# A change to a kernel

A Trainium2 kernel in raw Bass. Each change is traced through the code before it is run; then its result is given, and at the end why.

## The inputs

From the reference program:

~~~python
D_MODEL = 1024
BATCH = 1
SEQ = 1024
DEPTH = 2
QBLOCK = 128
WINDOW = 128
EPS = 1e-6
ROPE_THETA = 10000.0
MLA_HEADS = D_MODEL // 128
MLA_Q_RANK = D_MODEL // 4
MLA_KV_RANK = D_MODEL // 8
MLA_NOPE = 64
MLA_ROPE = 32
MLA_V = 64
SWA_HEADS = D_MODEL // 128
SWA_KV_HEADS = SWA_HEADS // 4
SWA_HEAD_DIM = 64
FOX_HEADS = D_MODEL // 64
FOX_HEAD_DIM = 64
FOX_WIDTH = FOX_HEADS * FOX_HEAD_DIM
FORGET_BIAS_INIT = 2.0
EVEN_WIDTH = MLA_HEADS * MLA_V + SWA_HEADS * SWA_HEAD_DIM
EVEN_SPLITS = (MLA_Q_RANK, MLA_KV_RANK, MLA_ROPE, SWA_HEADS * SWA_HEAD_DIM,
               SWA_KV_HEADS * SWA_HEAD_DIM, SWA_KV_HEADS * SWA_HEAD_DIM, EVEN_WIDTH)
ODD_SPLITS = (FOX_WIDTH, FOX_WIDTH, FOX_WIDTH, FOX_HEADS, FOX_WIDTH)
N_EVEN = (DEPTH + 1) // 2
N_ODD = DEPTH // 2
DEPTH_2 = 1
MIX_WIDTH = D_MODEL
MLSTM_WIDTH = D_MODEL // 2
MLSTM_HEADS = 4
MLSTM_HEAD_DIM = MLSTM_WIDTH // MLSTM_HEADS
CHUNK = 64
CONV_WIDTH = 4
POOL_WIDTH = MIX_WIDTH - MLSTM_WIDTH
MEM_LEN = 256
def setup_inputs(seed=0):
    out = dict(first_inputs(seed))
    for name, value in second_inputs(seed + 1).items():
        if name != "x":
            out[name + "_2"] = value
    return out
def setup_inputs(seed=0):
    import zlib
    import numpy as np
    out = dict(_drawn_inputs(seed))
    spreads = {}
    factors = {'e_g_in': 3.056,
     'e_g_q_a': 8.0,
     'e_g_kv_a': 8.0,
     'e_sinks': 36.514,
     'b_i_2': 64.0,
     'head_norm_g_2': 4.912,
     'router_bias_2': 2.912,
     'ln_moe_b_2': 2.853,
     'o_g_in': 8.0,
     'o_b_f': 5.364,
     'pool_scale_2': 3.677}
    for name, (base, spread) in spreads.items():
        noise = np.random.default_rng([zlib.crc32(name.encode()), seed]).standard_normal(out[name].shape)
        drawn = base * np.exp(spread * noise) if base else spread * noise
        out[name] = __import__('jax').numpy.asarray(drawn.astype(out[name].dtype))
    for name, factor in factors.items():
        out[name] = (out[name] * factor).astype(out[name].dtype)
    return out
~~~

## The kernel

This version passes the check below. Parts that the changes do not touch are left out, as marked.

~~~python
from contextlib import ExitStack
import concourse.bass as bass
from concourse import mybir
F32 = mybir.dt.float32
BF16 = mybir.dt.bfloat16
I32 = mybir.dt.int32
U32 = mybir.dt.uint32
ALU = mybir.AluOpType
ACT = mybir.ActivationFunctionType
AXX = mybir.AxisListType.X
MUL, ADD, SUB, MAX, MIN = ALU.mult, ALU.add, ALU.subtract, ALU.max, ALU.min
S = 1024
D = 1024
NT = 8
# ... lines 15 to 42 left out
KW = 256
class Event:
    def __init__(self, sem, base=0):
        self.sem, self.base, self.n = sem, base, 0
# ... lines 47 to 50 left out
    def again(self, n=0):
        at = self.block(n)
        return Event(self.sem, self.base + at)
class Waits:
# ... lines 55 to 60 left out
    def wait_ge(self, event, value):
        if value > self.seen.get(id(event), 0):
            self.eng.wait_ge(event.sem, event.base + value)
            self.seen[id(event)] = value
class Chain:
    def __init__(self, eng, sem):
        self.eng, self.sem, self.n = eng, sem, 0
# ... lines 68 to 72 left out
def program(nc, x, positions, e_g_in, e_w_in, e_g_q_a, e_w_q_up, e_g_kv_a, e_w_kv_up, e_sinks, e_w_out,
# ... lines 74 to 78 left out
    with ctx:
        def event(name):
            return Event(ctx.enter_context(nc.semaphore(name)))
        vec, act, pe, pool, sync = nc.vector, nc.scalar, nc.tensor, nc.gpsimd, nc.sync
# ... lines 83 to 86 left out
        IDX = ctx.enter_context(nc.sbuf_tensor("slots", [128, 32], I32))
        PUT = ctx.enter_context(nc.sbuf_tensor("places", [128, 32], I32))
# ... lines 89 to 92 left out
        x1 = nc.dram_tensor("x1_scratch", (S, D), F32).ap()
        x2 = nc.dram_tensor("x2_scratch", (S, D), F32).ap()
        x3 = nc.dram_tensor("x3_scratch", (S, D), F32).ap()
        x4 = nc.dram_tensor("x4_scratch", (S, D), F32).ap()
        x5 = nc.dram_tensor("x5_scratch", (S, D), F32).ap()
        decay_rows = nc.dram_tensor("decay_scratch", (4, S), F32).ap()
# ... lines 99 to 105 left out
        OT = area(32 * KW).rearrange("p (k s) -> p k s", k=8)
        WR = [area(16 * KW) for _ in range(4)]
        X0 = top[0]
        XB = [area(4 * KW) for _ in range(3)]
# ... lines 110 to 167 left out
        V = Waits(vec)
        C = Waits(act)
        P = Waits(pe)
        G = Waits(pool)
# ... lines 172 to 176 left out
        xn_done, x_turned = event("tile_normed"), event("tile_turned")
# ... lines 178 to 217 left out
        for e in (sq_done, eps_done, pow_done, xn_done, ht_a, ht_v):
# ... lines 219 to 223 left out
        def sp_entry():
            wi = e_w_in[0]
            load(XB[0], x[0][0:128, :], d_x[0])
            load(GN, row(e_g_in[0]), d_ge)
            load(CST, cst[:, 0:C_N], d_c)
            load(XB[1], x[0][128:256, :], d_x[1])
            load_k(wA, wi[:, 0:416], d_w[0])
            load(posi[:, :], positions[0].rearrange("(t p) -> p t", p=128), d_pos)
            load(XB[2], x[0][256:384, :], d_x[2])
# ... lines 233 to 236 left out
            for t in range(3, NT):
                Y.wait_ge(xn_done, t - 2)
                load(XB[t % 3], x[0][128 * t:128 * t + 128, :], d_x[t % 3])
# ... lines 240 to 311 left out
        def pe_entry():
            P.wait_ge(d_c, 16)
            for i in range(NT + 2):
                if i == 1:
                    P.wait_ge(const_done, 3)
                if i < NT:
                    P.wait_ge(xn_done, i + 1)
# ... lines 319 to 339 left out
        def act_entry_squares(t):
            C.wait_ge(d_x[t % 3], 16 * (t // 3 + 1))
            C.wait_ge(x_turned, 2 * t - 2)
            act.activation(XN[t % 2], XB[t % 3], ACT.Square, scale=1.0 / 32.0,
# ... lines 344 to 366 left out
        def dve_entry_norm(t):
            V.wait_ge(pow_done, t + 1)
            vec.scalar_tensor_tensor(XN[t % 2], XB[t % 3], ent[t % 3][:, 2:3], GN, MUL, MUL).then_inc(xn_done.sem, 1)
# ... lines 370 to 508 left out
        pv_done, gr_done, og_done = event("weighted_values"), event("gates_by_sums"), event("gated")
        f_pe, f_a, gate_done = event("filler_projected"), event("filler_out"), event("gate_ready")
        class Pairs:
# ... lines 512 to 544 left out
            def turned(self, eng, key):
# ... lines 546 to 555 left out
        def turned_out(st, eng, i, h):
            t, m = i % 8, i % 4
            for c in range(1 + t // 4):
                key = ("p", i, h, c)
                if st.by_act(key) == (eng is C):
                    w = min(4, t + 1 - 4 * c)
                    st.turned(eng, key)
# ... lines 563 to 596 left out
        def act_pairs(st, exponentials, filler):
            for s in range(st.n + 1):
# ... lines 599 to 604 left out
                if s >= 1:
                    for dst, src in turned_out(st, C, s - 1, 1):
                        act.activation(dst, src, ACT.Copy).then_inc(pt_a.sem, 1)
                    if s % 4 == 0 and st.by_act(("o", s // 4 - 1)):
                        st.turned(C, ("o", s // 4 - 1))
                        C.wait_ge(og_done, st.og + s // 4 - 1)
                        act.activation(st.GRT, bank(5), ACT.Copy).then_inc(pt_a.sem, 1)
        def dve_pairs(st, largest, gate, gate_ready, filler):
            for s in range(st.n + 2):
                if s < st.n:
                    largest(s)
                if 1 <= s <= st.n:
# ... lines 617 to 621 left out
                    if i >= 4:
                        st.turned(V, ("o", i // 4 - 1))
# ... lines 624 to 632 left out
                if 1 <= s <= st.n:
# ... lines 634 to 636 left out
                    if s % 4 == 0 and not st.by_act(("o", s // 4 - 1)):
                        st.turned(V, ("o", s // 4 - 1))
# ... lines 639 to 642 left out
        GE = [XB[2][:, 0:256], XB[2][:, 256:512]]
# ... lines 644 to 649 left out
        GT = [tiled(XB[0], 8), tiled(XB[1], 8)]
# ... lines 651 to 655 left out
        mla = Pairs(4, 10, 8, lambda i, h: PM[(2 * i + h) % 3], mla_turned_weights,
                    tiled(XB[2][:, 512:1024], 4), w1[:, 2560:3072])
# ... lines 658 to 681 left out
        def pe_mla_filler(s):
            q = s // 8 + 1
            if q > 3:
                for unit in SWA_AHEAD.get(s, ()):
# ... lines 686 to 707 left out
        def act_mla_filler(s):
# ... lines 709 to 711 left out
            for unit in SWA_AHEAD.get(s, ()):
# ... lines 713 to 740 left out
        def act_mla_exponentials(s):
            n, a8 = 128 * (s % 8 + 1), at8[s % 6]
            for h in range(2):
                C.wait_ge(mx_done, mla.mx + 2 * s + h + 1)
                if 2 * s + h >= 3:
                    i, h_ = divmod(2 * s + h - 3, 2)
                    mla.turned(C, ("p", i, h_, i % 8 // 4))
# ... lines 748 to 770 left out
        GRS = [tiled(scr(44, 512), 4), tiled(XB[2][:, 512:1024], 4)]
# ... lines 772 to 796 left out
        def pe_swa_unit(unit, b, free):
# ... lines 798 to 803 left out
            elif kind == "v":
                for k in range(NK):
                    m = mm(bank(b)[:, 0:128], HT[:, k, 128 * j:128 * j + 128], w_skv[:, k, 128:256], k == 0, k == 7)
            elif kind == "q":
# ... lines 808 to 815 left out
        def act_swa_unit(unit, b):
# ... lines 817 to 824 left out
            elif kind == "v":
                act.activation(VS[:, j, :], bank(b)[:, 0:128], ACT.Copy, scale=0.5).then_inc(f_a.sem, 1)
            elif kind == "q":
# ... lines 828 to 994 left out
        class Step:
            def __init__(self, sq):
                self.eps, self.pow, self.xn = eps_done.block(NT), pow_done.block(NT), xn_done.block(NT)
# ... lines 998 to 1000 left out
        def load_tile(src, t, st):
            d = d_x[t % 3]
            load(XB[t % 3], src[128 * t:128 * t + 128, :], d)
# ... lines 1004 to 1017 left out
        def act_out_squares(st, i, stored):
# ... lines 1019 to 1022 left out
            act.activation(XN[i % 2], XB[i % 3], ACT.Square, scale=1.0 / 32.0,
                           accum_out=ent[i % 3][:, 0:1]).then_inc(sq_done.sem, 1)
        def dve_out_sum(st, i, xb):
            buf = XB[i % 3]
# ... lines 1027 to 1029 left out
        def dve_out_norm(st, i, gains):
            s, buf = ent[i % 3], XB[i % 3]
# ... lines 1032 to 1035 left out
            vec.scalar_tensor_tensor(XN[i % 2], buf, s[:, 2:3], GN_O, MUL, MUL).then_inc(xn_done.sem, 1)
        xn_half = event("last_tile_half_normed")
        left_by_pool, right_by_pool, right_by_dve = lat_root, lat_normed, lat_out
        class PairStep:
            def __init__(self, sq, w, right, left, temps, made=0):
                self.eps, self.pow, self.xn = eps_done.block(NT), pow_done.block(NT), xn_done.block(NT)
                self.sq = sq_done.block(NT) if sq else None
                self.scaled = None if sq else sq_done.again(NT)
# ... lines 1044 to 1049 left out
                self.made, self.p1_done = lat_proj.again(7 * n), lat_sq.again(n)
                self.passed, self.added = lat_eps.again(5 * n), lat_turned.again(4 * n)
                self.left, self.right_p, self.right_v = left_by_pool.again(n + 1), right_by_pool.again(2), right_by_dve.again(2)
# ... lines 1053 to 1059 left out
        def pe_pair(st, p, i):
# ... lines 1061 to 1065 left out
            if 7 * n + i >= 4:
# ... lines 1067 to 1069 left out
                elif i4 in (4, 6):
# ... lines 1071 to 1076 left out
            elif i == 3:
                P.wait_ge(st.right_v, 1)
                P.wait_ge(st.left, n + 1)
            elif i == 5:
                P.wait_ge(st.right_p, 1)
            elif i == 6:
# ... lines 1083 to 1086 left out
        def pe_pair_turn(st, t):
            P.wait_ge(ht_a, st.a + t)
            P.wait_ge(ht_v, st.v + t)
            whole = (xn_done, st.xn + t + 1)
            halves = st.half is not None and t == NT - 1
            turn_tile(XN[t % 2], x_turned, ready=((xn_half, st.half + 1) if halves else whole, whole))
        def pe_out_pairs(st, names, before, more=None, ahead=None, late={}, begun=0, behind=None, turned=None):
# ... lines 1094 to 1116 left out
            if turned is not None:
                turned()
# ... lines 1119 to 1132 left out
        def act_pairs_rms(st, before, stored, made=0, ahead=None):
# ... lines 1134 to 1147 left out
        def act_pair_scale(st, t, xb):
            x_landed(C, xb, t)
            act.activation(XB[t % 3], XB[t % 3], ACT.Copy, scale=ALPHA).then_inc(st.scaled.sem, 1)
        def act_pairs_ln(st, before, xb, ahead=None, between=None, behind=None):
# ... lines 1152 to 1176 left out
        def dve_pair(st, p, i):
            n = p - st.first
            a, b, zb = XB[2 * p % 3], XB[(2 * p + 1) % 3], st.bank(p, i)
# ... lines 1180 to 1183 left out
            elif i == 2:
# ... lines 1185 to 1187 left out
            elif i == 3:
# ... lines 1189 to 1191 left out
            elif i == 4:
                V.wait_ge(st.added, 4 * n + 3)
                vec.tensor_tensor(a[:, 512:1024], a[:, 512:1024], zb, ADD).then_inc(res_done.sem, 1)
            elif i == 5:
# ... lines 1196 to 1201 left out
        def dve_pairs_rms(st, names, before, xb, gains, made=0):
# ... lines 1203 to 1241 left out
        def pool_pairs(st, names, before, xb, root_of, last=None):
# ... lines 1243 to 1247 left out
            for p in range(st.first, 4):
                n = p - st.first
                a, b = XB[2 * p % 3], XB[(2 * p + 1) % 3]
# ... lines 1251 to 1281 left out
        def pool_ln_root(st, i):
            s = lnst[i % 3]
# ... lines 1284 to 1287 left out
        shares_made, shares_out = angles_done.again(7), sin_done.again(7)
# ... lines 1289 to 1305 left out
        out1_over = over(res_done, xn_done, ht_a, ht_v, x_turned) + out1.over
        def sp_out1():
# ... lines 1308 to 1311 left out
            for t in range(NT):
                Y.wait_ge(res_done, out1.res + t + 1)
                sync.dma_start(x1[128 * t:128 * t + 128, :], XB[t % 3]).then_inc(d_sx[t % 3].sem, 16)
                if t + 3 < NT:
                    Y.wait_ge(xn_done, out1.xn + t + 1)
# ... lines 1317 to 1335 left out
        NLK = tiled(XB[2][:, 0:128], 8)
        ONEF = XB[2][:, 128:192]
        MX = XB[2][:, 192:200]
# ... lines 1339 to 1343 left out
        lc_turned, lc_out = (e.again() for e in (q_proj, q_roped))
        ring_made, ring_a, ring_v = (e.again() for e in (s_done, ex_done, mx_done))
        last_sums, tanh_done = p_turned.again(), pt_a.again()
        quad_made, quad_a, quad_v = lat_proj.again(7 * 15), lat_sq.again(15), lat_eps.again(7 * 15)
        left_made, right_made = lat_root.again(15), lat_normed.again(4)
        kmax_done, kmax_turned, m_known, m_spread = (e.again() for e in (sw_max, sw_turned, sw_added, ws_done))
        st_moved, st_exp, st_sum, st_pv, st_out = (e.again() for e in (pt_v, sw_exp, sw_out, pv_done, og_done))
        vt_turned, vt_a = q_turned.again(), qt_a.again()
        gates_done = sw_gr.again()
# ... lines 1353 to 1467 left out
        def pe_fox_unit(unit, ks=range(8)):
# ... lines 1469 to 1482 left out
        def pe_quad(n, j, part=0, parts=1):
# ... lines 1484 to 1488 left out
            if part == 0:
# ... lines 1490 to 1493 left out
                elif j == 1:
# ... lines 1495 to 1497 left out
                elif j == 2:
                    P.wait_ge(quad_a, n + 1)
                elif j == 3:
                    P.wait_ge(quad_v, 7 * n + 1)
                elif j == 4:
                    P.wait_ge(quad_v, 7 * n + 2)
                    P.wait_ge(right_made, 4)
                elif j == 5:
# ... lines 1506 to 1524 left out
        def dve_quad(n, j):
# ... lines 1526 to 1531 left out
            elif j == 2:
                vec.scalar_tensor_tensor(c11, zb, f, c11, MUL, ADD).then_inc(quad_v.sem, 1)
            elif j == 3:
                V.wait_ge(quad_v, 7 * n + 1)
                vec.scalar_tensor_tensor(c12, zb, f, c21, MUL, ADD).then_inc(quad_v.sem, 1)
            elif j == 4:
# ... lines 1538 to 1540 left out
            elif j == 5:
# ... lines 1542 to 1625 left out
        def pe_fox():
# ... lines 1627 to 1636 left out
            for u in range(FOX_STEPS):
                blocks, quad = fox_blocks(u), u < QUADS
                for c in range(len(blocks) // 4):
# ... lines 1640 to 1642 left out
                    elif quad and u % 2 == 0:
                        pe_quad(u, 1, c, 2)
                    elif quad and c < 3:
# ... lines 1646 to 1803 left out
        def dve_fox():
# ... lines 1805 to 1812 left out
            lf, e, zz = LC[0:16, :], NLC[0:16, :], XB[2][0:16, :]
# ... lines 1814 to 1825 left out
            vec.tensor_scalar(XB[2][:, 0:128], bank(5)[:, 0:128], -1.0, None, MUL).then_inc(lc_out.sem, 1)
# ... lines 1827 to 1892 left out
        out2_over = over(res_done, xn_done, ht_a, ht_v, x_turned) + out2.over
        def sp_out2():
# ... lines 1895 to 1897 left out
            for t in range(NT):
                Y.wait_ge(xn_done, out2.xn + t + 1)
# ... lines 1900 to 1957 left out
        d_small, d_hg = event("mixer_constants_landed"), d_ge.again(16)
        d_rows, d_wb = d_aug[2].again(16), [d.again(32) for d in d_aug[0:2]]
# ... lines 1960 to 2118 left out
        def dve_mix_prepare(h, j):
            if j == 2:
                dve_conv(h, 0, range(4))
            elif j == 4:
                dve_mix_silu(h, 0)
                dve_conv(h, 1, range(2))
            elif j == 5:
                dve_conv(h, 1, range(2, 4))
            elif j == 6:
                dve_mix_silu(h, 1)
            elif j == 7:
# ... lines 2130 to 2364 left out
        def dve_mixer():
# ... lines 2366 to 2376 left out
            for s in range(32 + 3):
# ... lines 2378 to 2392 left out
                elif s < 32:
# ... lines 2394 to 2401 left out
        def pe_pools(s):
            for piece in POOLS.get(s, ()):
# ... lines 2404 to 2417 left out
        def act_pools(s):
            for piece in POOLS.get(s, ()):
# ... lines 2420 to 2434 left out
        def dve_pools(s):
            for piece in POOLS.get(s - 1, ()):
# ... lines 2437 to 2455 left out
        lnst = [stats(18) for _ in range(3)]
# ... lines 2457 to 2464 left out
        def sp_out_ln(st, src, *dst, late=None):
            for t in range(NT):
                if t == NT - 1 and late is not None:
                    late()
                Y.wait_ge(xn_done, st.xn + t + 1)
# ... lines 2470 to 2473 left out
        def dve_layer_norm(st, t, gains, stored, per):
            s, buf, xn = lnst[t % 3], XB[t % 3], XN[t % 2]
# ... lines 2476 to 2482 left out
            if t == NT - 1:
                vec.scalar_tensor_tensor(xn[:, 0:512], xn[:, 0:512], s[:, 15:16], BN_L[:, 0:512], MUL,
                                         ADD).then_inc(xn_half.sem, 1)
                vec.scalar_tensor_tensor(xn[:, 512:1024], xn[:, 512:1024], s[:, 15:16], BN_L[:, 512:1024], MUL,
                                         ADD).then_inc(xn_done.sem, 1)
            else:
                vec.scalar_tensor_tensor(xn, xn, s[:, 15:16], BN_L, MUL, ADD).then_inc(xn_done.sem, 1)
        def dve_pairs_ln(st, names, before, gains, stored, per=16):
# ... lines 2491 to 2494 left out
            for p in range(4):
# ... lines 2496 to 2504 left out
                dve_layer_stats(lnst[2 * p % 3], XB[2 * p % 3])
# ... lines 2506 to 2509 left out
                dve_layer_stats(lnst[(2 * p + 1) % 3], XB[(2 * p + 1) % 3])
# ... lines 2511 to 2519 left out
        out3_over = over(res_done, xn_done, ht_a, ht_v, x_turned) + out3.over
# ... lines 2521 to 2540 left out
        d_mem = d_aug[2].again()
# ... lines 2542 to 2545 left out
        px_turned, px_a, px_v = mem_turned.again(), mem_a.again(), event("cross_out_by_dve")
# ... lines 2547 to 2558 left out
        qx_made, qx_first, qx_passed = lat_proj.again(28), lat_sq.again(4), lat_eps.again(28)
        qx_left, qx_right = lat_root.again(4), lat_normed.again(4)
# ... lines 2561 to 2569 left out
        def pe_cross_quad(n):
            landed(P, f"cross {n // 2}")
            e = XL[n % 2]
            for i in range(7):
# ... lines 2574 to 2585 left out
                elif i == 5:
# ... lines 2587 to 2661 left out
        def pe_cross():
# ... lines 2663 to 2679 left out
            for s in range(NT + 2):
# ... lines 2681 to 2688 left out
                for c in CROSS_VALUES.get(s, ())[:2]:
# ... lines 2690 to 2696 left out
                for c in CROSS_VALUES.get(s, ())[2:]:
# ... lines 2698 to 2731 left out
        def act_cross():
# ... lines 2733 to 2739 left out
            for s in range(NT + 2):
                for c in CROSS_VALUES.get(s, ())[:2]:
# ... lines 2742 to 2754 left out
                for c in CROSS_VALUES.get(s, ())[2:]:
                    act_cross_values(*c)
        def dve_cross():
# ... lines 2758 to 2766 left out
            for s in range(NT + 2):
# ... lines 2768 to 2771 left out
                for c in CROSS_VALUES.get(s, ())[:2]:
# ... lines 2773 to 2786 left out
                for c in CROSS_VALUES.get(s, ())[2:]:
# ... lines 2788 to 2795 left out
        out4_over = over(res_done, xn_done, ht_a, ht_v, x_turned, r_done) + out4.over
# ... lines 2797 to 2799 left out
        d_r = d_aug[3].again()
        WD = [scr(24, 2048), scr(32, 2048)]
        d_d = [d.again() for d in d_aug[0:2]]
# ... lines 2803 to 2808 left out
        def sp_out4():
# ... lines 2810 to 2826 left out
            sp_out_ln(out4, x3, x4, x5, late=first_down)
            load_expert(2)
            load_expert(3)
        def pe_route(t):
# ... lines 2831 to 2833 left out
            elif t == 5:
                pe_route_sum(0, range(4))
            elif t == 6:
# ... lines 2837 to 2839 left out
            elif t == 7:
# ... lines 2841 to 2904 left out
        def dve_route():
# ... lines 2906 to 2911 left out
            for i_ in range(2):
                vs(vec.tensor_scalar(HIC[:, 8 * i_:8 * i_ + 8], CST[:, C_TI:C_TI + 8], CST[:, C_TI:C_TI + 1], -float(S),
# ... lines 2914 to 2999 left out
                    vec.tensor_tensor(tiled(WHERE, 16)[:, :, 0:32], tiled(BLK, 16),
                                      v3(HIC, 1).to_broadcast([128, 16, 32]), MUL).then_inc(r_lo.sem, 1)
            V.wait_ge(r_idx, 1)
            vs(vec.tensor_copy(SLOT_LOW, bank(6)[:, 32:64]))
            vs.done()
            vs(vec.tensor_tensor(WHO, bank(6)[:, 0:32], SLOT_LOW, ADD))
            vs.done()
            vec.tensor_scalar(IDX[:, :], WHO, float(S), None, ADD).then_inc(r_index.sem, 1)
            vs(vec.scalar_tensor_tensor(GSL, WHO, 0.0, KIND, ALU.is_ge, MUL))
            vs.done()
            vec.scalar_tensor_tensor(PUT[:, :], WHO, float(S), GSL, ADD, ADD).then_inc(r_index.sem, 1)
            vs(vec.tensor_tensor(GWt, SCO, CH, MUL))
            vs(vec.tensor_reduce(PRE, bank(7)[:, 128:256].rearrange("p (t c) -> p c t", c=16), AXX, ADD))
            vs.done()
            vs(vec.tensor_reduce(MXC, PRE, AXX, MAX))
            vs.done()
            vec.tensor_scalar(FLG[:, :], MXC, float(LIMIT), None, ALU.is_gt).then_inc(flag_done.sem, 1)
            vs(vec.tensor_reduce(GM, v3(GWt, 16), AXX, ADD))
            vs.done()
            vs(vec.reciprocal(GM, GM))
            vs.done()
            vs(vec.tensor_scalar(GM, GM, 1.0 / ALPHA, None, MUL))
            vs.done()
            vs(vec.tensor_tensor(v3(GWt, 16), v3(GWt, 16), v3(GM, 1).to_broadcast([128, 8, 16]), MUL))
            for i_ in range(2):
                vs(vec.tensor_tensor(v3((TMP, FAR)[i_], 16), v3(SLOT, 16),
                                     v3(D12[:, 8 * i_:8 * i_ + 8], 1).to_broadcast([128, 8, 16]), ALU.is_equal))
            vs.done()
            for i_ in range(2):
                vs(vec.tensor_tensor((TMP, FAR)[i_], (TMP, FAR)[i_], GWt, MUL))
            vs.done()
            for i_ in range(2):
                vs(vec.tensor_reduce(G12[:, 8 * i_:8 * i_ + 8], v3((TMP, FAR)[i_], 16), AXX, ADD))
            vs.done()
        def dve_slot_gates():
            parts = [rb(16) for _ in range(3)]
            left = G12
            for i_ in range(3):
                vs(vec.tensor_copy(parts[i_], left))
                vs.done()
                if i_ < 2:
                    vs(vec.tensor_tensor(G_REST, left, parts[i_], SUB))
                    vs.done()
                    left = G_REST
                vec.tensor_tensor(v3(GATE3, 96)[:, :, 32 * i_:32 * i_ + 32], tiled(BLK, 16),
                                  v3(parts[i_], 1).to_broadcast([128, 16, 32]), MUL).then_inc(r_grow.sem, 1)
            V.wait_ge(r_gs, 1)
            vec.tensor_reduce(GSL, bank(6)[:, 0:96].rearrange("p (i c) -> p c i", c=32), AXX, ADD).then_inc(gs_done.sem, 1)
            V.wait_ge(gs_done, 1)
        GEX = [scr(40, 2 * NS), scr(41.5, 2 * NS)]
        HTs = [scr(43 + 1.5 * i, 2 * NS) for i in range(3)]
        YS = [scr(48, 1024), scr(52, 1024), scr(20, 1024)]
        OTf = [OT[:, k, :] for k in range(8)]
        XG = OTf[0:4]
        XT = [tiled(A[:, 12288 + 2048 * i:12288 + 2048 * i + 8 * NS], 8) for i in range(2)]
        d_xg = [event(f"rows_landed_{i}") for i in range(4)]
        d_put = event("rows_added_to_tokens")
        xg_turned, xt_a, xt_v = event("rows_turned"), event("rows_out_by_act"), event("rows_out_by_dve")
        gu_half, gu_done, ge_exp, ht_done = event("gate_projected"), event("up_projected"), event("gate_tanh"), event("hidden")
        dn_done, ys_a, ys_v = event("down_projected"), event("down_out_by_act"), event("down_out_by_dve")
        g_moe = d_g.block(32)
        def block_of(j):
            e = ORDER[2 * (j // 3)]
            return (2 * e, 2 * e + 1, 2 * (e + 4))[j % 3]
        def column(i):
            e = ORDER[2 * (i // 3)]
            return (2 * e, 2 * (e + 4), 2 * e + 1)[i % 3]
        def gather(j):
            c = block_of(j)
            G.wait_ge(xg_turned, 2 * (j - 3))
            pool.indirect_dma_start(out=XG[j % 4], out_offset=None, in_=x4,
                                    in_offset=bass.IndirectOffsetOnAxis(ap=IDX[:, c:c + 1].bitcast(U32), axis=0),
                                    bounds_check=S - 1, oob_is_err=False
                                    ).then_inc(d_xg[j % 4].sem, 16)
        UNITS = NT + 6
        mean_known, last_sq, last_gain = event("mean_known"), event("last_squares"), event("last_gained")
        n_eps, n_pow, n_xn = eps_done.block(UNITS), pow_done.block(UNITS), xn_done.block(UNITS)
        mean_known.block(UNITS)
        last_sq.block(UNITS)
        d_in = [d.again() for d in (*d_x, *d_sn)] + [event(f"sum_landed_{t}") for t in range(5, NT)]
        d_out = event("output_stored")
        for d_ in d_xg:
            d_.block(96)
        d_base = [d.again() for d in d_xg] + [event(f"last_rows_landed_{i}") for i in range(2)]
        FREE = [[WR[turns[i]][:, 1024 * k:1024 * k + 1024] for k in range(4)] for i in range(3)]
# ... lines 3085 to 3097 stand in the diff
            Y.wait_ge(xn_done, n_xn + t + 1)
            sync.dma_start(out[0][128 * t:128 * t + 128, :], unit(t)).then_inc(d_out.sem, 16)
        def act_unit(u):
# ... lines 3101 to 3108 stand in the diff
            C.wait_ge(last_sq, u)
            act.activation(XB[2], unit(u), ACT.Copy, scale=-1.0 / D, accum_out=a[:, 1:2]).then_inc(mean_known.sem, 1)
            C.wait_ge(mean_known, u + 1)
            act.activation(XB[2], unit(u), ACT.Square, bias=a[:, 1:2], accum_out=a[:, 2:3]).then_inc(last_sq.sem, 1)
        def dve_unit_gain(u):
            a = lnst[u % 3]
# ... lines 3115 to 3131 stand in the diff
                m = vec.scalar_tensor_tensor(z[:, 512 * h:512 * h + 512], bank((2, 6)[i % 2] + h), GSL[:, c:c + 1],
                                             z[:, 512 * h:512 * h + 512], MUL, ADD)
            m.then_inc(ys_v.sem, 1)
        def pool_unit_root(u):
            a = lnst[u % 3]
            G.wait_ge(eps_done, n_eps + u + 1)
# ... lines 3138 to 3146 stand in the diff
                                    bounds_check=S - 1, oob_is_err=False
                                    ).then_inc(d_base[u - NT].sem, 16)
        def pool_unit_put(u):
            c = unit_column(u)
            if u < NT + 3:
                G.wait_ge(d_out, 128)
            else:
# ... lines 3154 to 3160 stand in the diff
            G.wait_ge(ys_a, i + 1)
            G.wait_ge(ys_v, i + 1)
            G.wait_ge(d_put, 48 * (i // 3))
# ... lines 3164 to 3169 stand in the diff
            meet(G, out4_over)
            G.wait_ge(r_index, 1)
            for j in range(4):
                gather(j)
            G.wait_ge(r_index, 2)
            for y in range(7):
                for j in range(3 * y + 4, min(3 * y + 7, 24)):
                    gather(j)
# ... lines 3178 to 3204 stand in the diff
            pool_unit_root(13)
            pool_unit_put(12)
            pool_unit_put(13)
        def sp_moe():
            meet(Y, out4_over)
            for d, n in x4_stored:
                Y.wait_ge(d, n)
            load(XB[0], row(ln_moe_g_2[0]), d_g)
            load(XB[1], row(ln_moe_b_2[0]), d_g)
            for x in range(1, 13):
                Y.wait_ge(gu_done, x)
                load_expert(x + 3)
                Y.wait_ge(dn_done, 3 * ((x - 1) // 2 + 1))
                load_down(x + 1)
            Y.wait_ge(d_put, 288)
            for t in range(5):
                load_unit(t)
            Y.wait_ge(gu_done, 14)
            for t in range(5, NT):
                load_unit(t)
            for t in range(3):
                store_unit(t)
            Y.wait_ge(dn_done, 21)
            load_down(14)
            load_down(15)
            Y.wait_ge(d_put, 336)
            for t in range(3, NT):
                store_unit(t)
        def pe_moe_turn(j):
            P.wait_ge(d_xg[j % 4], 16 * (j // 4 + 1))
            if j != 1:
                P.wait_ge(xt_a, j)
                P.wait_ge(xt_v, j)
            turn_tile(XG[j % 4], xg_turned, turned_bank(j), turned_bank(j) + 1)
        def turned_bank(j):
            return 2 if j == 1 else 4
        def pe_moe_down(x):
# ... lines 3242 to 3248 stand in the diff
                    m = mm(bank((2, 6)[i % 2] + n), HTs[x % 3][:, NS * k:NS * k + 128], wd[:, k, 512 * n:512 * n + 512],
                           k == 0, k == 1)
                if n == 0 and x % 2 == 0 and x < 14:
                    pe_moe_turn(3 * (x // 2) + 4)
# ... lines 3253 to 3259 stand in the diff
                        for side in range(2):
                            m = mm(bank((2, 6)[i % 2] + n)[64 * side:64 * side + 64, :],
                                   HTs[(x - 1 + side) % 3][:, NS * k + 128:NS * k + 192],
                                   tiled(WD[side], 2)[:, k, 512 * n:512 * n + 512], k == 0, k == 1)
                m.then_inc(dn_done.sem, 1)
        def pe_moe():
            meet(P, out4_over)
            P.wait_ge(r_exp, 2)
            P.wait_ge(r_index, 2)
            for j in range(2):
                pe_moe_turn(j)
            for x in range(17):
                y = x // 2
                if x < 16:
                    landed(P, f"expert {x}")
                    P.wait_ge(xt_a, 3 * y + 2 + x % 2)
                    P.wait_ge(xt_v, 3 * y + 2 + x % 2)
                    P.wait_ge(ht_done, x)
                    for m_ in range(4):
                        gb = bank(m_ // 2)[:, NS * (m_ % 2):NS * (m_ % 2) + NS]
                        for k in range(NK):
                            m = mm(gb, wgu[x][:, k, 128 * m_:128 * m_ + 128], XT[x % 2][:, k, :], k == 0, k == 7)
                        if m_ == 1:
                            m.then_inc(gu_half.sem, 1)
                    m.then_inc(gu_done.sem, 1)
                if x == 0:
                    pe_slot_gates()
                    P.wait_ge(gs_done, 1)
                if x < 15:
                    pe_moe_turn(3 * y + 2 + x % 2)
                if x >= 1:
                    pe_moe_down(x - 1)
        def moe_turned(eng, copy, j, k0, src, done):
            y = j // 3
            if j % 3 == 1:
                eng.wait_ge(gu_done, 2 * y)
                for side in range(2):
                    m = copy(XT[side][:, k0:k0 + 4, 128:192], tiled(src, 4)[:, :, 64 * side:64 * side + 64])
            else:
                x = 2 * y + j % 3 // 2
                eng.wait_ge(gu_done, x - 1)
                m = copy(XT[x % 2][:, k0:k0 + 4, 0:128], tiled(src, 4))
            m.then_inc(done.sem, 1)
        def act_moe_turned(j):
            C.wait_ge(xg_turned, 2 * j + 1)
            moe_turned(C, lambda dst, src: act.activation(dst, src, ACT.Copy), j, 0, bank(turned_bank(j)), xt_a)
        def moe_turns(x):
            y = x // 2
            return [j for j in ((3 * y + 3, 3 * y + 4) if x % 2 else (3 * y + 2,)) if j < 24]
        def moe_downs(x):
            y = (x - 1) // 2
            return [] if x < 1 else [3 * y + 1, 3 * y + 2] if (x - 1) % 2 else [3 * y]
        def act_moe():
            meet(C, out4_over)
            C.wait_ge(r_index, 2)
            for j in range(2):
                act_moe_turned(j)
            for x in range(17):
                if x < 16:
                    C.wait_ge(gu_half, x + 1)
                    C.wait_ge(ht_done, x - 1)
                    act.activation(GEX[x % 2], bank(0)[:, 0:2 * NS], ACT.Tanh, scale=0.5).then_inc(ge_exp.sem, 1)
                for u in units_at(x, "gated"):
                    act_unit(u)
                for j in moe_turns(x):
                    act_moe_turned(j)
# ... lines 3326 to 3332 stand in the diff
                        C.wait_ge(d_put, 48 * ((i - 3) // 3 + 1))
                        act.activation(YS[i % 3][:, 0:512], bank((2, 6)[i % 2]), ACT.Identity,
                                       scale=GSL[:, c:c + 1]).then_inc(ys_a.sem, 1)
                    for u in units_behind(i):
                        act_unit(u)
            for u in range(NT, UNITS):
                act_unit(u)
        def dve_moe_turned(j):
            V.wait_ge(xg_turned, 2 * j + 2)
            moe_turned(V, vec.tensor_copy, j, 4, bank(turned_bank(j) + 1), xt_v)
        def dve_moe():
            meet(V, out4_over)
            for j in range(2):
                dve_moe_turned(j)
            dve_slot_gates()
            for x in range(17):
                if x < 16:
                    ge = GEX[x % 2]
                    V.wait_ge(ge_exp, x + 1)
                    vs(vec.scalar_tensor_tensor(ge, ge, 1.0, bank(0)[:, 0:2 * NS], ADD, MUL))
                    vs.done()
                    for u in units_at(x, "gated"):
                        dve_unit(u)
                    V.wait_ge(gu_done, x + 1)
                    V.wait_ge(dn_done, 3 * ((x - 3) // 2 + 1))
                    vec.scalar_tensor_tensor(HTs[x % 3], ge, 0.5, bank(1)[:, 0:2 * NS], MUL, MUL).then_inc(ht_done.sem, 1)
                for j in moe_turns(x):
                    dve_moe_turned(j)
# ... lines 3361 to 3377 stand in the diff
            dve_unit(11)
            dve_unit(12)
            dve_unit(13)
            dve_unit_out(13)
        fb_w = [d.again() for d in d_w[0:2]]
        for d_, n_ in ((xg_turned, 48), (xt_a, 24), (ht_done, 16), (dn_done, 24), (ge_exp, 16)):
            d_.block(n_)
        fb_z, fb_h, fb_t, fb_tc, fb_y, fb_add, fb_x = (
            e.again() for e in (proj_done, ht_done, xg_turned, xt_a, dn_done, res_done, ge_exp))
        fb_mean, fb_sq, fb_eps, fb_pow, fb_xn = (e.again() for e in (mean_known, last_sq, eps_done, pow_done, xn_done))
        fb_end, fb_st, fb_step, fb_x4 = event("all_summed"), event("all_stored"), event("all_step"), event("all_tokens_landed")
        vf = Chain(vec, fb_step.sem)
        gw3 = v3(GWt, 16)
        HS = [scr(40 + 2 * i, 512) for i in range(2)]
        HF = [scr(44 + 2 * i, 256) for i in range(2)]
        def sp_all():
            Y.wait_ge(d_put, 432)
            Y.wait_ge(d_out, 128)
            Y.wait_ge(xn_done, n_xn + UNITS)
            Y.wait_ge(xg_turned, 48)
            Y.wait_ge(gu_done, 16)
            Y.wait_ge(dn_done, 24)
            load(OT, x4.rearrange("(t p) c -> p t c", p=128), fb_x4)
            for e in range(16):
                Y.wait_ge(fb_y, 8 * (e - 1))
                wb = tiled(WR[e % 2], 8)
                load_k(wb[:, :, 0:256], w_gate_2[0][e], fb_w[e % 2])
                load_k(wb[:, :, 256:512], w_up_2[0][e], fb_w[e % 2])
                load_k(tiled(WD[e % 2], 2), w_down_2[0][e], fb_w[e % 2])
            for t in range(NT):
                Y.wait_ge(fb_xn, t + 1)
                sync.dma_start(out[0][128 * t:128 * t + 128, :], HT[:, t, :]).then_inc(fb_st.sem, 16)
        def pe_all():
            for e in range(16):
                wb, wd = tiled(WR[e % 2], 8), tiled(WD[e % 2], 2)
                P.wait_ge(fb_w[e % 2], 48 * (e // 2 + 1))
                for t in range(NT):
# ... lines 3415 to 3421 stand in the diff
                    m.then_inc(fb_z.sem, 1)
                    P.wait_ge(fb_h, i + 1)
                    P.wait_ge(fb_tc, i - 1)
                    for k in range(2):
                        m = tr(bank(4 + i % 2)[:, 128 * k:128 * k + 128], HS[i % 2][:, 128 * k:128 * k + 128])
                    m.then_inc(fb_t.sem, 1)
                    P.wait_ge(fb_tc, i + 1)
                    P.wait_ge(fb_add, i - 1)
                    yb = bank(2 * (i % 2), 2)
                    for n in range(2):
                        for k in range(2):
                            m = mm(yb[:, 512 * n:512 * n + 512], HF[i % 2][:, 128 * k:128 * k + 128],
                                   wd[:, k, 512 * n:512 * n + 512], k == 0, k == 1)
                    m.then_inc(fb_y.sem, 1)
        def act_all():
            for i in range(128):
                C.wait_ge(fb_z, i + 1)
                C.wait_ge(fb_t, i - 1)
                act.activation(HS[i % 2][:, 256:512], bank(6 + i % 2)[:, 0:256], ACT.Exp, scale=-1.0).then_inc(fb_x.sem, 1)
                C.wait_ge(fb_t, i + 1)
                C.wait_ge(fb_y, i - 1)
                act.activation(HF[i % 2], bank(4 + i % 2)[:, 0:256], ACT.Copy).then_inc(fb_tc.sem, 1)
            C.wait_ge(fb_add, 128)
            for t in range(NT):
                C.wait_ge(fb_xn, t)
                C.wait_ge(fb_sq, t)
                act.activation(XB[2], OTf[t], ACT.Copy, scale=-1.0 / D, accum_out=lnst[0][:, 1:2]).then_inc(fb_mean.sem, 1)
                C.wait_ge(fb_mean, t + 1)
                act.activation(XB[2], OTf[t], ACT.Square, bias=lnst[0][:, 1:2], accum_out=lnst[0][:, 2:3]).then_inc(fb_sq.sem, 1)
        def pool_all():
            for t in range(NT):
                G.wait_ge(fb_eps, t + 1)
                root(lnst[0][:, 4:5], lnst[0][:, 3:4]).then_inc(fb_pow.sem, 1)
        def dve_all():
            V.wait_ge(fb_x4, 16)
            for i in range(128):
                e, t = i // 8, i % 8
                hs, zb = HS[i % 2], bank(6 + i % 2)
                V.wait_ge(fb_x, i + 1)
                vf(vec.tensor_scalar(hs[:, 256:512], hs[:, 256:512], 1.0, None, ADD))
                vf.done()
                vf(vec.reciprocal(hs[:, 256:512], hs[:, 256:512]))
                vf.done()
                vf(vec.scalar_tensor_tensor(hs[:, 0:256], hs[:, 256:512], gw3[:, t, e:e + 1], zb[:, 0:256], MUL, MUL))
                vf.done()
                vec.tensor_tensor(hs[:, 0:256], hs[:, 0:256], zb[:, 256:512], MUL).then_inc(fb_h.sem, 1)
                V.wait_ge(fb_y, i + 1)
                V.wait_ge(fb_add, i)
                vec.tensor_tensor(OT[:, t, :], OT[:, t, :], bank(2 * (i % 2), 2), ADD).then_inc(fb_add.sem, 1)
            V.wait_ge(fb_add, 128)
            for t in range(NT):
                a, o = lnst[0], HT[:, t, :]
                V.wait_ge(fb_mean, t + 1)
                vf(vec.scalar_tensor_tensor(o, OTf[t], a[:, 1:2], XB[0], ADD, MUL))
                V.wait_ge(fb_sq, t + 1)
                vec.tensor_scalar(a[:, 3:4], a[:, 2:3], 1.0 / D, LN_EPS / ALPHA ** 2, MUL, ADD).then_inc(fb_eps.sem, 1)
                V.wait_ge(fb_pow, t + 1)
                vf.done()
                vec.scalar_tensor_tensor(o, o, a[:, 4:5], XB[1], MUL, ADD).then_inc(fb_xn.sem, 1)
            V.wait_ge(fb_xn, NT)
            vec.memset(GSL, 0.0).then_inc(fb_end.sem, 1)
        def all_end(eng):
            eng.wait_ge(fb_end, 1)
            eng.wait_ge(fb_st, 16 * NT)
        def sp_last():
            Y.wait_ge(d_out, 128)
            Y.wait_ge(d_put, 432)
        def sp_program():
            sp_entry()
            sp_window()
            sp_fox_first()
            sp_out1()
            sp_fox()
            sp_out2()
            sp_mixer()
            sp_out3()
            sp_cross()
            sp_out4()
            sp_moe()
        def pe_program():
# ... lines 3502 to 3511 left out
            pe_out_pairs(out3, ("out 3a", "out 3b"), mix_used, ahead=pe_cross_ahead,
                         late={(0, 1): pe_mix_last_30, (0, 3): pe_mix_last_31, (3, 0): lambda: P.wait_ge(hn_out, 32),
                               (3, 5): lambda: pe_cross_memory(0), (3, 6): lambda: pe_cross_memory(1)},
                         turned=lambda: P.wait_ge(mem_a, 4))
# ... lines 3516 to 3604 left out
def kernel(**inputs):
# ... lines 3606 to 3618 left out
    args.append(nc.dram_tensor("out_0_dram", (1, S, D), F32, kind="ExternalOutput").ap())
# ... lines 3620 to 3622 left out
~~~

## The check

Each version is built for the chip and then run in the instruction-level simulator with its race detector on. The run must end, and the outputs must be finite and agree with the reference within bounds. A version can fail by a data race, a semaphore race, a deadlock, NaN or inf, wrong values, a read of memory that it has not written, or a refusal by the build. The simulator fills memory that was never written with NaN and refuses most reads of bytes that still belong to an earlier tile. The race detector takes semaphore waits and drains, with what follows from them, as order. Queue order serves between TensorE's matmuls and transposes, except in the row-tile case below; on another engine it does not order a compute instruction's write after an earlier compute instruction's read, whatever the distance. It also counts as data races, when nothing orders them, two engines on one PSUM bank and 32-partition quadrant, reads included; two matmuls from different row tiles of one tiling mode into one bank and quadrant; and two Pool instructions in which different Q7 cores both read or both write the same 16 partitions, the cores being counted from each operand's start partition. A wait on an engine's compute instruction covers its earlier compute instructions. Most reads of SBUF or PSUM bytes last written under another tensor's name are refused, padding included.

## Change 1, to the kernel above

~~~diff
--- before.py
+++ after.py
@@ -3085,13 +3085,15 @@
         def unit(u):
             if u < NT:
                 return FREE[0][u] if u < 4 else scr(56, 1024) if u == 4 else FREE[1][u - 5]
-            return FREE[2][u - NT] if u < NT + 3 else OTf[u - NT - 3]
+            return YS[u - NT] if u < NT + 3 else OTf[u - NT - 3]
+        def unit_out(u):
+            return FREE[2][u - NT] if NT <= u < NT + 3 else unit(u)
         def unit_column(u):
             return column(u - NT + 18)
         def units_at(x, place):
-            return {(13, "turned"): (0, 1), (14, "gated"): (3,), (14, "turned"): (4,), (15, "gated"): (7,)}.get((x, place), ())
+            return {(13, "turned"): (0,), (14, "gated"): (2,), (14, "turned"): (3,), (15, "gated"): (6, 7)}.get((x, place), ())
         def units_behind(i):
-            return {18: (2,), 19: (5,), 20: (6,)}.get(i, ())
+            return {18: (1,), 19: (4,), 20: (5,)}.get(i, ())
         def load_unit(t):
             load(unit(t), x5[128 * t:128 * t + 128, :], d_in[t])
         def store_unit(t):
@@ -3101,8 +3103,6 @@
             a = lnst[u % 3]
             if u < NT:
                 C.wait_ge(d_in[u], 16)
-            elif u < NT + 3:
-                C.wait_ge(d_base[u - NT], 16)
             else:
                 C.wait_ge(ys_v, u - NT + 19)
             C.wait_ge(xn_done, n_xn + u - 2)
@@ -3115,17 +3115,19 @@
             V.wait_ge(d_g, g_moe + 32)
             V.wait_ge(last_sq, u + 1)
             vec.tensor_scalar(a[:, 3:4], a[:, 2:3], 1.0 / D, LN_EPS / ALPHA ** 2, MUL, ADD).then_inc(eps_done.sem, 1)
-            vec.scalar_tensor_tensor(unit(u), unit(u), a[:, 1:2], XB[0], ADD, MUL).then_inc(last_gain.sem, 1)
+            if u == NT:
+                V.wait_ge(gu_done, 15)
+            vec.scalar_tensor_tensor(unit_out(u), unit(u), a[:, 1:2], XB[0], ADD, MUL).then_inc(last_gain.sem, 1)
         def dve_unit_out(u):
             V.wait_ge(pow_done, n_pow + u + 1)
             V.wait_ge(last_gain, u + 1)
-            vec.scalar_tensor_tensor(unit(u), unit(u), lnst[u % 3][:, 4:5], XB[1], MUL, ADD).then_inc(xn_done.sem, 1)
+            vec.scalar_tensor_tensor(unit_out(u), unit_out(u), lnst[u % 3][:, 4:5], XB[1], MUL, ADD).then_inc(xn_done.sem, 1)
         def dve_unit(u):
             dve_unit_gain(u)
             if u:
                 dve_unit_out(u - 1)
         def dve_rows_added(i):
-            c, z = column(i), unit(i - 21 + NT + 3)
+            c, z = column(i), unit(i - 18 + NT)
             V.wait_ge(dn_done, i + 1)
             V.wait_ge(d_base[i - 18], 16)
             for h in range(2):
@@ -3138,9 +3140,7 @@
             root(a[:, 4:5], a[:, 3:4]).then_inc(pow_done.sem, 1)
         def pool_unit_rows(u):
             c = unit_column(u)
-            if u < NT + 3:
-                G.wait_ge(gu_done, 15)
-            else:
+            if u >= NT + 3:
                 G.wait_ge(xg_turned, 48)
             pool.indirect_dma_start(out=unit(u), out_offset=None, in_=x5[0:S, :],
                                     in_offset=bass.IndirectOffsetOnAxis(ap=IDX[:, c:c + 1].bitcast(U32), axis=0),
@@ -3154,7 +3154,7 @@
                 G.wait_ge(d_put, 384)
             G.wait_ge(xn_done, n_xn + u + 1)
             pool.indirect_dma_start(out=out[0], out_offset=bass.IndirectOffsetOnAxis(
-                ap=PUT[:, c:c + 1].bitcast(U32), axis=0), in_=unit(u), in_offset=None,
+                ap=PUT[:, c:c + 1].bitcast(U32), axis=0), in_=unit_out(u), in_offset=None,
                 bounds_check=S - 1, oob_is_err=False).then_inc(d_put.sem, 16)
         def pool_put(i):
             c = column(i)
@@ -3164,6 +3164,12 @@
             pool.indirect_dma_start(out=x5, out_offset=bass.IndirectOffsetOnAxis(
                 ap=PUT[:, c:c + 1].bitcast(U32), axis=0), in_=YS[i % 3], in_offset=None,
                 bounds_check=S - 1, oob_is_err=False, compute_op=ADD).then_inc(d_put.sem, 16)
+        def pool_rows_put(i):
+            c = column(i)
+            G.wait_ge(ys_v, i + 1)
+            pool.indirect_dma_start(out=x5, out_offset=bass.IndirectOffsetOnAxis(
+                ap=PUT[:, c:c + 1].bitcast(U32), axis=0), in_=YS[i - 18], in_offset=None,
+                bounds_check=S - 1, oob_is_err=False).then_inc(d_put.sem, 16)
         def pool_moe():
             for d, n in x4_stored:
                 G.wait_ge(d, n)
@@ -3178,27 +3184,29 @@
                 if y < 6:
                     for i in range(3 * y, 3 * y + 3):
                         pool_put(i)
+            G.wait_ge(d_put, 288)
+            for u in (8, 9, 10):
+                pool_unit_rows(u)
             pool_unit_root(0)
-            pool_unit_root(1)
             for d in d_in:
                 G.wait_ge(d, 16)
-            pool_put(18)
-            for u in (2, 3, 4):
+            for d in d_base[0:3]:
+                G.wait_ge(d, 16)
+            pool_rows_put(18)
+            for u in (1, 2, 3):
                 pool_unit_root(u)
-            pool_put(19)
+            pool_rows_put(19)
+            pool_unit_root(4)
+            pool_rows_put(20)
             pool_unit_root(5)
-            pool_put(20)
             pool_unit_root(6)
             G.wait_ge(d_put, 336)
-            for u in (11, 8, 12, 9, 13, 10):
+            for u in (11, 12, 13):
                 pool_unit_rows(u)
-            pool_unit_root(7)
-            pool_unit_root(8)
-            pool_unit_root(9)
-            pool_unit_put(8)
-            pool_unit_root(10)
-            pool_unit_put(9)
-            pool_unit_put(10)
+            for u in (7, 8, 9, 10):
+                pool_unit_root(u)
+            for u in (8, 9, 10):
+                pool_unit_put(u)
             pool_unit_root(11)
             pool_unit_root(12)
             pool_unit_put(11)
@@ -3242,7 +3250,7 @@
             wd, i = tiled(WD[x % 2], 2), 3 * (x // 2) + x % 2
             P.wait_ge(ht_done, x + 1)
             P.wait_ge(d_d[x % 2], 16 * (x // 2 + 1))
-            P.wait_ge(ys_a, min(i - 1, 21))
+            P.wait_ge(ys_a, min(i - 1, 18))
             P.wait_ge(ys_v, i - 1)
             for n in range(2):
                 for k in range(2):
@@ -3253,7 +3261,7 @@
             m.then_inc(dn_done.sem, 1)
             if x % 2:
                 i += 1
-                P.wait_ge(ys_a, min(i - 1, 21))
+                P.wait_ge(ys_a, min(i - 1, 18))
                 P.wait_ge(ys_v, i - 1)
                 for n in range(2):
                     for k in range(2):
@@ -3326,7 +3334,7 @@
                 for u in units_at(x, "turned"):
                     act_unit(u)
                 for i in moe_downs(x):
-                    if i < 21:
+                    if i < 18:
                         c = column(i)
                         C.wait_ge(dn_done, i + 1)
                         C.wait_ge(gs_done, 1)
@@ -3361,17 +3369,19 @@
                 for u in units_at(x, "turned"):
                     dve_unit(u)
                 for i in moe_downs(x):
-                    if i < 21:
+                    if i < 18:
                         c = column(i)
                         V.wait_ge(dn_done, i + 1)
                         V.wait_ge(d_put, 48 * ((i - 3) // 3 + 1))
                         vec.tensor_scalar(YS[i % 3][:, 512:1024], bank((3, 7)[i % 2]), GSL[:, c:c + 1], None, MUL).then_inc(ys_v.sem, 1)
+                    elif i < 21:
+                        dve_rows_added(i)
                     for u in units_behind(i):
                         dve_unit(u)
                 if x == 15:
                     dve_unit(8)
+                    dve_unit(9)
                     dve_rows_added(21)
-                    dve_unit(9)
                     dve_unit(10)
             dve_rows_added(22)
             dve_rows_added(23)
@@ -3415,7 +3425,7 @@
                     i = 8 * e + t
                     P.wait_ge(fb_h, i - 1)
                     if i == 0:
-                        P.wait_ge(ys_a, 21)
+                        P.wait_ge(ys_a, 18)
                         P.wait_ge(ys_v, 24)
                     for k in range(NK):
                         m = mm(bank(6 + i % 2), HT[:, k, 128 * t:128 * t + 128], wb[:, k, :], k == 0, k == 7)
~~~

### Trace

1. The hunks in order.
- `unit`/`unit_out`: units 8, 9 and 10 are read from `YS[0..2]`, and their results go to `FREE[2]`. `units_at` and `units_behind` shift units earlier.
- `act_unit`: the `d_base` wait goes. Units 8 to 10 now wait `ys_v` 19, 20 and 21.
- `dve_unit_gain`/`dve_unit_out`: `unit_out` becomes the destination, with a `gu_done` 15 wait at u == 8.
- `dve_rows_added`: `z = unit(i - 18 + NT)`, so it also serves i = 18..20 on `d_base[0..2]`.
- `pool_unit_rows`: the `gu_done` 15 wait goes. Only u >= 11 waits `xg_turned` 48.
- `pool_unit_put` reads `unit_out`. The new `pool_rows_put` does a plain scatter of `YS[i-18]` to `x5`.
- `pool_moe`: gathers for units 8, 9 and 10 are issued right after `d_put` 288, and the roots are reordered.
- `pe_moe_down` and `pe_all`: `ys_a` is capped at 18. ACT stops at i < 18, and DVE handles 18..20 with both halves.

2. YS reuse. Unit 8 gathers into `YS[0]`, last written for i = 15 and read by `pool_put(15)`. The new `G.wait_ge(d_put, 288)` is 18 puts of 16, so puts 0..17 have landed and all three YS buffers are read out. `pool_put(17)` also waited `ys_a` 18 and `ys_v` 18, so the writers are finished. Index columns out of bounds leave rows untouched, but those rows hold finite values stored under the same YS names. Closed.

3. x5 ordering. Does the plain scatter overwrite rows still being read? Pool waits every `d_in` at 16 and `d_base[0:3]` at 16 before `pool_rows_put(18)`, so the bulk loads and the three gathers have landed. The scatter carries base plus gated value, where the old put accumulated. If a token occurred in two of columns 18..20, one addition would be lost. The old three puts of a group were accumulates that could be in flight together (`48 * (i // 3)` is one threshold for all three), and units 11..13 take one base each. `block_of` and `column` pair e with e+4. The routing lines that would decide whether one token can hold both are left out, so nothing rests on this.

4. Semaphores of the new early gathers. `d_base = [d.again() for d in d_xg] + ...`, so `d_base[0]`, `[1]` and `[2]` are the physical semaphores of `d_xg[0]`, `[1]` and `[2]` after 96. Each `d_xg` takes six token gathers: `[0]` ends with j = 20, `[1]` with 21, `[2]` with 22 and `[3]` with 23. PE consumes them by `P.wait_ge(d_xg[j % 4], 16 * (j // 4 + 1))`, which for j = 20..23 is 96. Are these waits passed before Pool issues the unit gathers that add 16 to the same semaphores?

5. PE order by hand. Loop x = 11 does turn 3*5+2+1 = 18, then `pe_moe_down(10)`, whose inner turn is 19. Loop x = 12 does turn 20, then `pe_moe_down(11)` with i = 16 and i = 17, reaching `dn_done` 18. Loop x = 13 does the x = 13 gate and up products, turn 21, then `pe_moe_down(12)` with turn 22 inside. Loop x = 14 does turn 23.

6. Pool order. At y = 5 it issues gathers 19, 20 and 21, then puts 15, 16 and 17. At y = 6 it issues gather 22 after `xg_turned` 38 and gather 23 after `xg_turned` 40, which by the thresholds means tiles up to 19 are turned. Then comes `d_put` 288. The strongest fact behind 288 is `pool_put(17)`, which waited `ys_a` 18 and `ys_v` 18, hence `dn_done` 18, hence PE at the end of loop 12. Turn 20 is before that, so unit 8 on `d_xg[0]` is ordered after the wait for 96.

7. For unit 9 on `d_xg[1]`, turn 21 is in loop 13, after the last PE event that Pool has observed. Could ACT or DVE supply it? In their x = 12 pass, `moe_turns(12)` is (20,), then `moe_downs(12)` is 16 and 17. Tiles 21 and 22 come at x = 13. Neither covers it. `pool_put` waits only `ys_a`, `ys_v` and `d_put`, and Pool has no wait on `d_xg` itself.

8. Could the common Pool queue order gather 22's completion before unit 10's? The Trainium skill's DMA page says nothing orders DMAs across the 16 engines, and that two DMAs in flight on one semaphore let a wait pass on the later one's increments. `d_xg[2]` stands at 80 with gather 22 partly landed; unit 10's gather adds up to 16; PE's wait for 96 can be met by a mixture. PE would then turn `XG[2]` before its rows are in.

9. Check against the removed code. The former order began with unit 11, whose `G.wait_ge(xg_turned, 48)` stood before the gathers of 8, 9 and 10. It proved that all 24 tiles were turned and so every wait for 96 had passed. The new order drops that cover for 8, 9 and 10. Units 11 to 13 keep it. The later `d_base` waits need 112 in all, so they are sound; the fault is only in PE's wait for 96 on `d_xg[2]`.

10. PSUM and caps. With DVE alone reading both halves for i >= 18, PE at i = 20 waits `ys_v` 19, which covers the banks of i = 18. At i = 19 it waits `ys_a` 18 and `ys_v` 18, covering i = 17. Closed.

11. Results and buffers. `pool_rows_put(18)` reads `YS[0]` after `ys_v` 19; later writes go to `FREE[2]`, so YS is not overwritten. The `FREE[2]` write waits `gu_done` 15 at u = 8, and units 9 and 10 follow on DVE. The removed Pool wait used the same threshold. Closed.

12. Deadlock. Root 0 precedes `d_in`, and DVE needs it at i = 18. Root 1 comes after `ys_v` 19, and DVE needs it at x = 14 gated, after rows 18. Roots 2 and 3 precede `pool_rows_put(19)`; root 4 follows it and is needed behind i = 20. Roots 5 and 6 follow `ys_v` 21 and are needed at x = 15. Root 7 needs only `xg_turned` 48 and `d_put` 336 first. `load_down(14)` waits `dn_done` 21 and unit 2's output, both reachable. No cycle appears.

13. Weighing. The unordered increment on `d_xg[2]` against PE's wait for 96 is a property of the order graph, present even if the timing is benign. No other fault is established. The forecast is a semaphore race report at the gather of unit 10.

Verdict before the run: it fails with a semaphore race (chance of passing: 10 in 100).

### Result

The version failed with a semaphore race.

~~~text
SemaphoreRace: PE (I-7878) waits for semaphore $227 rows_landed_2 >= 96, which can be met by Pool (I-17127) (incremented it to 96) and also by Pool (I-17141) (incremented it to 112): on hardware the wait may pass after either.
~~~

## Trying a fix

Steps 7 and 8 found it. PE (I-7878) is turn 22 waiting `rows_landed_2` at 96; Pool I-17127 is gather 22, and I-17141, reaching 112, is unit 10's gather on `d_base[2]`. Unit 10's semaphore is to be another.

~~~diff
--- before.py
+++ after.py
@@ -3081,5 +3081,5 @@
         for d_ in d_xg:
             d_.block(96)
-        d_base = [d.again() for d in d_xg] + [event(f"last_rows_landed_{i}") for i in range(2)]
+        d_base = [event(f"last_rows_landed_{i}") for i in range(2)] + [d.again() for d in d_xg]
         FREE = [[WR[turns[i]][:, 1024 * k:1024 * k + 1024] for k in range(4)] for i in range(3)]
         def unit(u):
~~~

Units 8 and 9 get the two fresh semaphores. Unit 10 shares `rows_landed_0`, whose last wait, turn 20, precedes `dn_done` 18 and so the gathers behind `d_put` 288. Units 11 to 13 take the other three behind `xg_turned` 48. No semaphore is added and no order of work changes, so no new deadlock arises. The remaining risk is a fault hidden by the first, such as the plain scatters or a token held by two of columns 18 to 20. Chance of passing: 80 in 100.

The patched version passed the check.

The run confirms that fresh semaphores for units 8 and 9 and `rows_landed_0` for unit 10 satisfy the check; the patched version was not run on a chip. The patch cures the fault: no new increment can meet a wait for 96 early. It adds no wait and gives up no part of the change. Unit 10's safety rests on turn 20 preceding `d_put` 288. New semaphores are not the only mend: a Pool wait for `xg_turned` 46 before the gathers of units 8 to 10 would also order them after turns 21 and 22, but it would hold the gathers back until then (not run).

## Why change 1 failed

The rule, which the check's message applies, is that an increment that a `>=` wait for DMA increments did not count is safe only when ordered after that wait, or after the increments it counted. Before the change, unit 11's wait for `xg_turned` 48 ordered it after the waits. The Trainium skill's DMA page supports harm on a chip: two DMAs in flight on one semaphore can fill a count before the first has landed, so PE could turn stale rows (not run).

The trace in hindsight. The forecast before the first run was right. Steps 5 to 9 decided it, and they hold for unit 10: the last PE work that Pool has seen lies in loop 12, while turn 22 lies in loop 13. The message names only the pair of turn 22 and unit 10. Step 6's finding for `d_xg[0]` is what lets the patched version keep unit 10 on that semaphore. Its pass bears out steps 10 to 12 for the simulator. Step 1 is wrong that `units_at` and `units_behind` shift units earlier: units 1 to 6 each move to a later place (unit 1 from `(13, "turned")` to behind i = 18, for example), and units 0 and 7 keep theirs. Step 12 uses the new places, so the verdict does not depend on the slip. Step 3 left its overlap question open on left-out routing lines; the pass answers it only for the test's inputs.

To carry over. When a DMA is moved earlier and its semaphore is a reused one with a base, check that the new increments are ordered after every old wait on that semaphore, or after the increments which that wait counted; a data-buffer wait such as `d_put` shows the first only for the waits that precede what it covers.
